# A change to a kernel

A Trainium2 kernel in raw Bass. Each change is traced through the code before it is run; then its result is given, and at the end why.

## The inputs

From the reference program:

~~~python
D_MODEL = 1024
BATCH = 1
SEQ = 2048
DEPTH = 2
N_A_LAYERS = DEPTH // 2
N_B_LAYERS = DEPTH - N_A_LAYERS
CONV_WIDTH = 3
N_HEADS = 8
HEAD_DIM = 64
ATT_WIDTH = N_HEADS * HEAD_DIM
Q_BLOCK = 128
RMS_EPS = 1e-6
DEPTH_2 = 1
D_MIX = 1024
POOL_WINDOWS = (2, 4, 8, 16)
POOL_WIDTH = 512
POOL_GROUP = POOL_WIDTH // len(POOL_WINDOWS)
N_KV_HEADS = 2
ATTN_WIDTH = N_HEADS * HEAD_DIM
KV_WIDTH = N_KV_HEADS * HEAD_DIM
N_IDX_HEADS = 8
IDX_DIM = 64
TOPK_MAX = 256
ROPE_THETA = 10000.0
EPS = 1e-6
SPLITS = (POOL_WIDTH, POOL_WIDTH, ATTN_WIDTH, KV_WIDTH, KV_WIDTH, ATTN_WIDTH,
          N_IDX_HEADS * IDX_DIM, IDX_DIM, N_IDX_HEADS)
D_IN_PROJ = 2888
_drawn_inputs = setup_inputs
def setup_inputs(seed=0):
    out = dict(first_inputs(seed))
    for name, value in second_inputs(seed + 1).items():
        if name != "x":
            out[name + "_2"] = value
    return out
def setup_inputs(seed=0):
    import zlib
    import numpy as np
    out = dict(_drawn_inputs(seed))
    spreads = {}
    factors = {'norm_kv': 6.591, 'norm_b': 6.823, 'b_ada_2': 5.373, 'q_norm_w_2': 8.0, 'k_norm_w_2': 8.0}
    for name, (base, spread) in spreads.items():
        noise = np.random.default_rng([zlib.crc32(name.encode()), seed]).standard_normal(out[name].shape)
        drawn = base * np.exp(spread * noise) if base else spread * noise
        out[name] = __import__('jax').numpy.asarray(drawn.astype(out[name].dtype))
    for name, factor in factors.items():
        out[name] = (out[name] * factor).astype(out[name].dtype)
    return out
~~~

## The kernel

This version passes the check below. Parts that the changes do not touch are left out, as marked.

~~~python
import concourse.bass as bass
import numpy as np
from concourse import mybir
from contextlib import ExitStack, contextmanager
F32 = mybir.dt.float32
F32R = mybir.dt.float32r
ALU = mybir.AluOpType
ACT = mybir.ActivationFunctionType
P = 128
SEQ, DM = 2048, 1024
TILES = SEQ // P
KC = DM // P
NT = SEQ // 512
EPS = 1e-6
class Alloc:
    def __init__(self, nc, ctx):
        self.nc, self.ctx = nc, ctx
    def sb(self, name, shape, dt=F32):
        return self.ctx.enter_context(self.nc.sbuf_tensor("s_" + name, shape, dt))
    def ps(self, name, shape, dt=F32):
        return self.ctx.enter_context(self.nc.psum_tensor("p_" + name, shape, dt))
# ... lines 22 to 25 left out
        al = Alloc(nc, ctx)
# ... lines 27 to 97 left out
        al = Alloc(nc, ctx)
        raw = al.sb("mx_raw", [P, 4, KC, P])
# ... lines 100 to 105 left out
        ps = [al.ps(f"mx_ps{s}", [P, SEQ]) for s in range(2)]
        ORDER = (1, 2, 3, 0)
        w_in = [sem(f"mx_w_in{j}") for j in range(4)]
        cw_in, hi_done, lo_done, product = sem("mx_cw_in"), sem("mx_hi_done"), sem("mx_lo_done"), sem("mx_product")
# ... lines 110 to 189 left out
        al = Alloc(nc, ctx)
# ... lines 191 to 213 left out
        product, added, squared, rooted = sem("oa_product"), sem("oa_added"), sem("oa_squared"), sem("oa_rooted")
# ... lines 215 to 263 left out
            def leave(t, j):
                act.wait_ge(transposed, t + 3)
                act.wait_ge(t_out[j], (t - j) * 8 + 16)
                nc.scalar.activation(stage[:, j], pt[j][:], ACT.Copy).then_inc(staged, 1)
                act.wait_ge(staged, t + 1)
                act.dma_start(xn_v[bass.ds(t, 1)].rearrange("a p k n -> (a p) k n"), stage[:, j]).then_inc(t_out[j], 16)
# ... lines 270 to 345 left out
def phase_project(nc, sem, pre, weights, norms, xt_hi, xt_lo, out_t, xt_src=None):
    with ExitStack() as ctx:
        al = Alloc(nc, ctx)
        raw = al.sb(pre + "_raw", [P, 2, KC, P])
# ... lines 350 to 353 left out
        scale = al.sb(pre + "_scale", [P, len(weights), KC])
        ps = [al.ps(f"{pre}_ps{j}", [P, SEQ]) for j in range(2)]
# ... lines 356 to 359 left out
        x_hi, x_lo, product, staged = sem(pre + "_x_hi"), sem(pre + "_x_lo"), sem(pre + "_product"), sem(pre + "_staged")
        w_v, base, blocks, tails = [], [], [], []
        at = 0
# ... lines 363 to 446 left out
            def leave(b, j, cols):
                dve.wait_ge(product, b + 3)
                dve.wait_ge(out_done[j], (b - j) * 8 + 16)
                nc.vector.tensor_copy(stage[0:cols, j], ps[j][0:cols, :]).then_inc(staged, 1)
# ... lines 451 to 485 left out
HD = 64
HEADS = 8
CHUNK = 1024
# ... lines 489 to 495 left out
    FAR = -float(2 ** 100)
# ... lines 497 to 504 left out
        al = Alloc(nc, ctx)
        k_raw = al.sb("st_k_raw", [P, 2, SEQ])
        q_raw = al.sb("st_q_raw", [P, 2, SEQ])
        v_raw = al.sb("st_v_raw", [P, SEQ])
# ... lines 509 to 514 left out
        arg = al.sb("st_arg", [P, 2, CHUNK])
        prob = al.sb("st_prob", [P, 2, 512])
# ... lines 517 to 521 left out
        turn = [al.ps(f"st_turn{j}", [P, 512]) for j in range(2)]
        o_ps = [al.ps(f"st_o{j}", [HD, P]) for j in range(2)]
        k_in, q_in, v_in = sem("st_k_in"), sem("st_q_in"), sem("st_v_in")
# ... lines 525 to 529 left out
        turned, p_ready, weighed = sem("st_turned"), sem("st_p_ready"), sem("st_weighed")
        o_left, o_out = sem("st_o_left"), sem("st_o_out")
        rows = kvqg_t.rearrange("(w b p) t -> w b p t", w=4, p=P)
# ... lines 533 to 608 left out
                def leave(u):
                    qb, s = units[u][:2]
                    done = last_of.index(u)
                    dve.wait_ge(weighed, i * G + (g_base[u] + len(groups[u]) + 2))
                    nc.vector.tensor_copy(o_sb[:, s, qb * P:qb * P + P], o_ps[done % 2][:]).then_inc(o_left, 1)
# ... lines 614 to 690 left out
def phase_modulation(nc, sem, c_in, w_ada, b_ada, norm_w, shift, scale_w, gate_row):
    PARTS = 2
    W = 3 * DM // PARTS
    with ExitStack() as ctx:
        al = Alloc(nc, ctx)
# ... lines 696 to 699 left out
        bias = al.sb("mo_bias", [P, 3 * DM])
        norm_b = al.sb("mo_norm", [P, DM])
        mod = al.sb("mo_mod", [P, 3 * DM])
        ps = [al.ps(f"mo_ps{j}", [P, W]) for j in range(PARTS)]
        w_in = [sem(f"mo_w_in{j}") for j in range(4)]
        c_ready, wide, rows_in, used, added, done = (sem("mo_c_ready"), sem("mo_wide"), sem("mo_rows_in"), sem("mo_used"),
# ... lines 706 to 708 left out
        STEPS = PARTS * KC
# ... lines 710 to 748 left out
def phase_out_b(nc, sem, x1, o_t, kvqg_t, w_out_b, norm_f, shift, scale_w, ident, xf, xt_hi, xt_lo):
    AC = HEADS * HD // P
    with ExitStack() as ctx:
        al = Alloc(nc, ctx)
# ... lines 753 to 775 left out
        product, added, squared, rooted, inverted = sem("ob_product"), sem("ob_added"), sem("ob_squared"), sem("ob_rooted"), sem("ob_inverted")
        normed, scaled, shifted, transposed, hi_done, lo_done = (sem("ob_normed"), sem("ob_scaled"), sem("ob_shifted"), sem("ob_transposed"),
# ... lines 778 to 816 left out
        def _(act):
# ... lines 818 to 839 left out
            def leave(t, j):
                act.wait_ge(transposed, t + 3)
                nc.scalar.activation(xt_hi[:, :, bass.ds(t * P, P)], pt[j][:], ACT.Copy).then_inc(hi_done, 1)
# ... lines 843 to 856 left out
        def _(dve):
# ... lines 858 to 868 left out
            def invert(n, j):
                dve.wait_ge(rooted, n + 1)
                nc.vector.reciprocal(rinv[:, 4 * j:4 * j + 1], root[:, 4 * j:4 * j + 1]).then_inc(inverted, 1)
                dve.wait_ge(inverted, n + 1)
            def add(t, j):
# ... lines 874 to 936 left out
WINDOWS = (2, 4, 8, 16)
HALO = max(WINDOWS)
IDX_HEADS = 8
TOP = 256
KV_HEADS = 2
ROW_U, ROW_GP, ROW_Q, ROW_K, ROW_V, ROW_GA, ROW_QI, ROW_KI, ROW_WI = (int(r) for r in np.cumsum([0, 512, 512, 512, 128, 128, 512, 512, 64]))
D_PROJ = ROW_WI + IDX_HEADS
ROT_Q, ROT_K, ROT_QI, ROT_KI, ROT_ROWS = 0, 512, 640, 1152, 1216
def phase_pool_rope(nc, sem, p_t, w_pool, pool_scale, q_norm, k_norm, cos_t, sin_t, inv_count, mix_t, rot_t):
    WIDTHS = len(WINDOWS)
# ... lines 947 to 949 left out
    with ExitStack() as ctx:
        al = Alloc(nc, ctx)
# ... lines 952 to 954 left out
        scale = al.sb("pr_scale", [P, WIDTHS])
# ... lines 956 to 965 left out
        ps = [al.ps(f"pr_ps{j}", [P, SEQ]) for j in range(2)]
        const_in, ones_ready, done = sem("pr_const_in"), sem("pr_ones_ready"), sem("pr_chain")
# ... lines 968 to 976 left out
        def _(sp):
            def load(n):
                row, rows, _, _ = rotated[n]
# ... lines 980 to 991 left out
            with nc.allow_non_contiguous_dma(reason="a few vectors, once"):
                sp.dma_start(scale[:], pool_scale.rearrange("(g p) -> p g", p=P)).then_inc(const_in, 16)
                for n in range(NORMED):
                    w = (q_norm if n < 4 else k_norm).rearrange("(p a) -> p a", a=1)
                    for at in range(0, P, 32):
                        half = at % HD
# ... lines 998 to 1038 left out
        def _(dve):
            count = [0]
            def then(ins):
                count[0] += 1
                ins.then_inc(done, 1)
                dve.wait_ge(done, count[0])
            def rotate(n):
                _, rows, norm, _ = rotated[n]
# ... lines 1047 to 1065 left out
                nc.vector.tensor_tensor(a, a, r, ALU.mult).then_inc(turned, 1)
            def window(g):
# ... lines 1068 to 1085 left out
                nc.vector.scalar_tensor_tensor(other[:, 2 * HALO:], now[:, 2 * HALO:], 1.0 / w, u[:, HALO:],
                                               ALU.mult, ALU.subtract).then_inc(pooled, 1)
            def mix(g):
                dve.wait_ge(mixed, g + 1)
                nc.vector.tensor_scalar(u[:], ps[1][:], scale[:, g:g + 1], None, ALU.mult).then_inc(u_ready, 1)
# ... lines 1091 to 1099 left out
        def _(pe):
# ... lines 1101 to 1108 left out
            def pool_mix(g):
                last = sums[1] if WINDOWS[g].bit_length() % 2 == 0 else sums[0]
# ... lines 1111 to 1113 left out
                ins.then_inc(mixed, 1)
            pe.wait_ge(const_in, N_CONST)
            for n in range(len(rotated)):
                if n < 2 * WIDTHS and n % 2 == 0:
# ... lines 1118 to 1139 stand in the diff
            for m, (at, n) in enumerate(parts(qb)):
                number[kind, qb, h, m] = len(products)
                products.append((kind, qb, h, m, at, n))
    group_at, n_groups = {}, 0
    for qb in blocks:
        for h in range(HEADS):
            group_at[qb, h] = n_groups
# ... lines 1147 to 1162 stand in the diff
        qi_two = al.sb("sa_qi_two", [P, 2, HEADS, P], F32R)
# ... lines 1164 to 1176 stand in the diff
        bit_f = al.sb("sa_bit_f", [P, BITS])
        pref = al.sb("sa_pref", [P, 1], mybir.dt.int32)
        flip = al.sb("sa_flip", [P, 1], mybir.dt.int32)
        cand = al.sb("sa_cand", [P, 1], mybir.dt.int32)
# ... lines 1181 to 1189 stand in the diff
        qi_in = [sem(f"sa_qi_in{j}") for j in range(2)]
# ... lines 1191 to 1197 stand in the diff
        q_v = rot_t[ROT_Q:ROT_Q + 512, :].rearrange("(h d) (t n) -> t d h n", d=HD, n=P)
        o_v = mix_t[POOL:, :].rearrange("(h d) (t n) -> t d h n", d=HD, n=P)
        key_rows = [(ROT_KI, ki_hi[:], ki_lo[:])] + [(ROT_K + HD * g, k_hi[:, g], k_lo[:, g]) for g in range(KV_HEADS)]
        block = ctx.enter_context(nc.Block())
        def left(eng, n):
            kind, qb, h, m, _, _ = products[n]
            if kind == "index":
                eng.wait_ge(relu_done, relus[qb, h, m] + 1)
            else:
                eng.wait_ge(masked, masks[qb, h, m] + 1)
# ... lines 1208 to 1220 stand in the diff
                for half in range(2):
# ... lines 1222 to 1235 stand in the diff
                sp.wait_ge(o_out[j], 16 * (TILES // 2))
        @block.gpsimd
        def _(pool):
# ... lines 1239 to 1246 stand in the diff
                    assert qb < 2
                    nc.gpsimd.memset(bias[:, qb, 0:keys(qb)], 0.0).then_inc(ones_set, 1)
                    pool.wait_ge(ones_set, qb + 2)
                    own = bias[:, qb, qb * P:qb * P + P]
                    nc.gpsimd.affine_select(out=own, in_=own, compare_op=ALU.is_ge, fill=FAR, base=0,
                                            pattern=[[-1, P]], channel_multiplier=1).then_inc(causal, 1)
        @block.scalar
# ... lines 1254 to 1262 stand in the diff
                j = qb % 2
                act.wait_ge(q_in[j], 32 * (qb // 2 + 1))
                if qb >= 2:
                    act.wait_ge(product, number["attend", qb - 2, HEADS - 1, len(parts(qb - 2)) - 1] + 1)
                nc.scalar.activation(q_two[:, j], q_raw[:, j], ACT.Copy, scale=HD ** -0.5).then_inc(q_hi, 1)
            for n, (_, hi, _) in enumerate(key_rows):
# ... lines 1269 to 1275 stand in the diff
                                 scale=HD ** -0.5 * IDX_HEADS ** -0.5).then_inc(wi_left, 1)
            for g in range(TILES // 4):
                act.wait_ge(v_turned, g + 1)
                for kv in range(KV_HEADS):
# ... lines 1280 to 1285 stand in the diff
                        split_q(qb + 1)
                    for h in range(HEADS):
                        for m, (at, n) in enumerate(parts(qb)):
                            r = relus[qb, h, m]
                            act.wait_ge(product, number[kind, qb, h, m] + 1)
                            if r >= 2:
                                act.wait_ge(scored, r - 1)
                            nc.scalar.activation(relu[:, r % 2, 0:n], pr[number[kind, qb, h, m] % 2][:, 0:n], ACT.Relu).then_inc(relu_done, 1)
# ... lines 1294 to 1316 stand in the diff
                dve.wait_ge(q_hi, qb + 1)
                flat = lambda t: t[HD:P, j].rearrange("p h n -> p (h n)")
                nc.vector.scalar_tensor_tensor(flat(q_two), flat(q_raw), HD ** -0.5, flat(q_two).bitcast(F32),
                                               ALU.mult, ALU.subtract).then_inc(q_lo, 1)
            def add_scores(qb):
                for h in range(HEADS):
# ... lines 1323 to 1427 stand in the diff
            for t in range(TILES):
                ins = nc.tensor.transpose(turn[0][:, t * IDX_HEADS:(t + 1) * IDX_HEADS], wi_raw[:, t * P:t * P + P], ident[0:IDX_HEADS, 0:IDX_HEADS])
            ins.then_inc(wi_turned, 1)
            for g in range(TILES // 4):
                if g == 1:
                    pe.wait_ge(wi_left, 1)
                if g >= 2:
                    pe.wait_ge(v_left, g - 1)
                for t in range(4):
                    ins = nc.tensor.transpose(turn[(g + 1) % 2][:, t * P:t * P + P], v_raw[:, (g * 4 + t) * P:(g * 4 + t + 1) * P], ident[:])
                ins.then_inc(v_turned, 1)
            pe.wait_ge(key_lo, len(key_rows))
            pe.wait_ge(v_left, TILES // 4)
            pe.wait_ge(ones_set, 1)
# ... lines 1442 to 1448 stand in the diff
                kv = h // (HEADS // KV_HEADS)
                for g, w in quads(at, width):
                    hi, lo = (ki_hi[:, g:g + w], ki_lo[:, g:g + w]) if kind == "index" else (k_hi[:, kv, g:g + w], k_lo[:, kv, g:g + w])
                    nc.tensor.matmul(pr[n % 2][:, g - at:g - at + w], q, hi, start=True, stop=False)
                    ins = nc.tensor.matmul(pr[n % 2][:, g - at:g - at + w], q, lo, start=False, stop=True)
                ins.then_inc(product, 1)
            def weigh(qb, h, m):
                n = keys(qb)
                t = qb * HEADS + h
                at, w = quads(0, n)[m]
                g = group_at[qb, h] + m
                if m == 0 and t >= 2:
                    pe.wait_ge(o_ready, t - 1)
                pe.wait_ge(p_ready, g + 1)
                for c in range(0, w, P):
                    ins = nc.tensor.matmul(o_ps[t % 2][:], v_one[:, (at + c) // P, h // (HEADS // KV_HEADS), :], prob[:, g % 2, c:c + P],
                                           start=at + c == 0, stop=at + c + P == n)
                ins.then_inc(weighed, 1)
            def turn_one(qb, h, m):
# ... lines 1468 to 1474 stand in the diff
                    ins = nc.tensor.transpose(turn[g % 2][:, c:c + P], arg[:, h % 2, at + c:at + c + P], ident[:])
                ins.then_inc(turned, 1)
            for kind, qb in order:
                first = number[kind, qb, 0, 0]
                each = len(parts(qb))
                if kind == "index":
# ... lines 1481 to 1486 stand in the diff
                    if h + 1 < HEADS:
                        for m in range(each):
                            scores(first + (h + 1) * each + m)
# ... lines 1490 to 1495 left out
def phase_out_2(nc, sem, xf, mix_t, p_t, w_out, gate_row, out):
    with ExitStack() as ctx:
        al = Alloc(nc, ctx)
# ... lines 1499 to 1514 left out
        m_hi_done, m_lo_done, product, scaled, added = sem("oc_m_hi"), sem("oc_m_lo"), sem("oc_product"), sem("oc_scaled"), sem("oc_added")
# ... lines 1516 to 1594 left out
        def _(pe):
# ... lines 1596 to 1600 left out
            with pe.Fori(0, PAIRS) as i:
                for j in range(2):
# ... lines 1603 to 1610 left out
                    ins.then_inc(product, 1)
def program(nc, a):
    def dram(name, shape):
        return nc.dram_tensor(name, shape, F32, kind="Internal").ap()
    y_t, x1, xn_t, kvqg_t = dram("d_y_t", [DM, SEQ]), dram("d_x1", [SEQ, DM]), dram("d_xn_t", [DM, SEQ]), dram("d_kvqg_t", [4 * 512, SEQ])
    o_t, gate_row, xf = dram("d_o_t", [512, SEQ]), dram("d_gate_row", [DM]), dram("d_xf", [SEQ, DM])
    p_t, rot_t, mix_t = dram("d_p_t", [D_PROJ, SEQ]), dram("d_rot_t", [ROT_ROWS, SEQ]), dram("d_mix_t", [DM, SEQ])
# ... lines 1618 to 1620 left out
        def sem(name):
            taken.append(nc.alloc_semaphore(name=name))
            return taken[-1]
# ... lines 1624 to 1626 left out
    def halves(ctx, name):
        al = Alloc(nc, ctx)
        return al.sb(name + "_hi", [P, KC, SEQ], F32R), al.sb(name + "_lo", [P, KC, SEQ], F32R)
    with ExitStack() as ctx:
        ident = Alloc(nc, ctx).sb("ident", [P, P])
        with ExitStack() as inner:
            xt = halves(inner, "h_a")
            with semaphores() as sem:
                phase_norm_x(nc, sem, a["x"][0], a["norm_a"][0], ident, *xt)
            with semaphores() as sem:
                phase_mixer(nc, sem, a["w_in_a"][0], a["conv_a"][0], *xt, y_t)
        with semaphores() as sem:
            phase_out_a(nc, sem, a["x"][0], a["w_out_a"][0], y_t, ident, x1, xn_t)
        with ExitStack() as inner, semaphores() as sem:
            phase_project(nc, sem, "pb", [a["w_kv"], a["w_in_b"][0]], [a["norm_kv"], a["norm_b"][0]], *halves(inner, "h_b"), kvqg_t, xn_t)
        with semaphores() as sem:
            phase_stick(nc, sem, kvqg_t, o_t, ident)
        with ExitStack() as inner:
            xt = halves(inner, "h_2")
            with ExitStack() as rows:
# ... lines 1647 to 1650 left out
                with semaphores() as sem:
                    phase_out_b(nc, sem, x1, o_t, kvqg_t, a["w_out_b"][0], a["norm_f"], shift, scale_w, ident, xf, *xt)
            with semaphores() as sem:
                phase_project(nc, sem, "p2", [a["w_in_2"][0]], [None], *xt, p_t)
        with semaphores() as sem:
# ... lines 1656 to 1662 stand in the diff
          "norm_w_2", "w_ada_2", "b_ada_2", "w_in_2", "q_norm_w_2", "k_norm_w_2", "w_pool_2", "pool_scale_2", "w_out_2")
def shape_constants():
    half = HD // 2
    freqs = np.float32(10000.0) ** (-np.arange(half, dtype=np.float32) / np.float32(half))
    angle = (np.arange(SEQ, dtype=np.float32)[:, None] * freqs[None, :]).astype(np.float32).T
    cos, sin = np.cos(angle), np.sin(angle)
# ... lines 1669 to 1675 stand in the diff
    nc = bacc.Bacc("TRN2", target_bir_lowering=False, num_devices=1)
    arrays = {name: np.ascontiguousarray(inputs[name]) for name in INPUTS}
    arrays.update(shape_constants())
# ... lines 1679 to 1683 left out
~~~

## The check

Each version is built for the chip and then run in the instruction-level simulator with its race detector on. The run must end, and the outputs must be finite and agree with the reference within bounds. A version can fail by a data race, a semaphore race, a deadlock, NaN or inf, wrong values, a read of memory that it has not written, or a refusal by the build. The simulator fills memory that was never written with NaN and refuses most reads of bytes that still belong to an earlier tile.

## Change 1, to the kernel above

~~~diff
--- before.py
+++ after.py
@@ -1118,22 +1118,28 @@
                     pool_mix(n // 2)
                 if n < NORMED:
                     sum_squares(n)
-def phase_select_attend(nc, sem, p_t, rot_t, bit_int, bit_val, mix_t, ident):
+def phase_select_attend(nc, sem, p_t, rot_t, bit_int, bit_val, half_powers, rank_row, mix_t, ident):
     CHUNK = 1024
     FAR = -1e30
     LOWEST = -3e38
     BITS = 31
+    STEPS = 12
+    BEST = 8
+    REPAIR = 4 * BITS + 11
     blocks = range(TILES)
     selecting = [qb for qb in blocks if P * (qb + 1) > TOP]
+    first_selecting = selecting[0]
     def keys(qb):
         return P * (qb + 1)
     def parts(qb):
         return [(at, min(CHUNK, keys(qb) - at)) for at in range(0, keys(qb), CHUNK)]
     def quads(at, n):
         return [(g, min(512, at + n - g)) for g in range(at, at + n, 512)]
-    order = [("index", 0)]
+    def place_of(qb):
+        return qb - first_selecting
+    order = []
     for qb in blocks:
-        order += ([("index", qb + 1)] if qb + 1 < TILES else []) + [("attend", qb)]
+        order += ([("index", qb + 1)] if qb + 1 in selecting else []) + [("attend", qb)]
     number, products = {}, []
     for kind, qb in order:
         for h in range(HEADS):
@@ -1147,16 +1153,14 @@
             n_groups += len(quads(0, keys(qb)))
     relus, masks = {}, {}
     for kind, qb, h, m, _, _ in products:
-        (relus if kind == "index" else masks)[qb, h, m] = len(relus if kind == "index" else masks)
+        kept_in = relus if kind == "index" else masks
+        kept_in[qb, h, m] = len(kept_in)
     with ExitStack() as ctx:
         al = Alloc(nc, ctx)
         ki_hi = al.sb("sa_ki_hi", [P, SEQ], F32R)
         ki_lo = al.sb("sa_ki_lo", [P, SEQ], F32R)
         k_hi = al.sb("sa_k_hi", [P, KV_HEADS, SEQ], F32R)
         k_lo = al.sb("sa_k_lo", [P, KV_HEADS, SEQ], F32R)
-        raw = al.sb("sa_raw", [P, SEQ])
-        v_raw = al.sb("sa_v_raw", [P, SEQ])
-        wi_raw = al.sb("sa_wi_raw", [IDX_HEADS, SEQ])
         v_one = al.sb("sa_v_one", [P, TILES, KV_HEADS, P])
         w_idx = al.sb("sa_w_idx", [P, TILES, IDX_HEADS])
         qi_raw = al.sb("sa_qi_raw", [P, 2, HEADS, P])
@@ -1164,13 +1168,15 @@
         q_raw = al.sb("sa_q_raw", [P, 2, HEADS, P])
         q_two = al.sb("sa_q_two", [P, 2, HEADS, P], F32R)
         relu = al.sb("sa_relu", [P, 2, CHUNK])
-        score = al.sb("sa_score", [P, SEQ])
+        score = al.sb("sa_score", [P, 2, SEQ])
         tied = al.sb("sa_tied", [P, SEQ])
         place = al.sb("sa_place", [P, SEQ])
+        raw, v_raw, wi_raw = score[:, 1], place, tied[0:IDX_HEADS]
         bias = al.sb("sa_bias", [P, 2, SEQ])
         arg = al.sb("sa_arg", [P, 2, SEQ])
         prob = al.sb("sa_prob", [P, 2, 512])
         top = al.sb("sa_top", [P, 2, 2])
+        minus_top = al.sb("sa_minus_top", [P, 2])
         denom = al.sb("sa_denom", [HD, 2, P])
         o_sb = al.sb("sa_o", [HD, 2, HEADS, P])
         bit_i = al.sb("sa_bit_i", [P, BITS], mybir.dt.int32)
@@ -1181,9 +1187,23 @@
         kept = al.sb("sa_kept", [P, 1], mybir.dt.int32)
         thr = al.sb("sa_thr", [P, 1], mybir.dt.int32)
         count = al.sb("sa_count", [P, 8])
+        edge = al.sb("sa_edge", [P, 3])
+        halves = al.sb("sa_halves", [P, STEPS])
+        width = al.sb("sa_width", [P, STEPS])
+        guess = al.sb("sa_guess", [P, 1])
+        go_up = al.sb("sa_go_up", [P, 1])
+        ranks = al.sb("sa_ranks", [P, BEST + 1])
+        short = al.sb("sa_short", [P, 1])
+        is_rank = al.sb("sa_is_rank", [P, BEST + 1])
+        best = al.sb("sa_best", [P, BEST + 1])
+        cut = al.sb("sa_cut", [P, 1])
+        bad = al.sb("sa_bad", [P, 1])
+        n_bad = al.sb("sa_n_bad", [1, 1], mybir.dt.int32)
         pr = [al.ps(f"sa_pr{j}", [P, CHUNK]) for j in range(2)]
         turn = [al.ps(f"sa_turn{j}", [P, 512]) for j in range(2)]
-        o_ps = [al.ps(f"sa_o{j}", [P, P]) for j in range(2)]
+        o_both = al.ps("sa_o", [P, 2, P])
+        o_ps = [o_both[:, j] for j in range(2)]
+        bad_ps = al.ps("sa_bad_sum", [1, 1])
         raw_in, vw_in, bits_in = sem("sa_raw_in"), sem("sa_vw_in"), sem("sa_bits_in")
         key_hi, key_lo, ones_set = sem("sa_key_hi"), sem("sa_key_lo"), sem("sa_ones_set")
         v_turned, v_left, wi_turned, wi_left = sem("sa_v_turned"), sem("sa_v_left"), sem("sa_wi_turned"), sem("sa_wi_left")
@@ -1191,7 +1211,8 @@
         q_in = [sem(f"sa_q_in{j}") for j in range(2)]
         qi_hi, qi_lo, q_hi, q_lo = sem("sa_qi_hi"), sem("sa_qi_lo"), sem("sa_q_hi"), sem("sa_q_lo")
         product, relu_done, scored, causal = sem("sa_product"), sem("sa_relu_done"), sem("sa_scored"), sem("sa_causal")
-        step, selected, masked, shifted = sem("sa_step"), sem("sa_selected"), sem("sa_masked"), sem("sa_shifted")
+        ranged, step, selected, repaired = sem("sa_ranged"), sem("sa_step"), sem("sa_selected"), sem("sa_repaired")
+        bad_summed, bad_read, masked, negated, raised = sem("sa_bad_summed"), sem("sa_bad_read"), sem("sa_masked"), sem("sa_negated"), sem("sa_raised")
         turned, p_ready, weighed, o_ready, o_out = sem("sa_turned"), sem("sa_p_ready"), sem("sa_weighed"), sem("sa_o_ready"), [sem(f"sa_o_out{j}") for j in range(2)]
         inverted = sem("sa_inverted")
         qi_v = rot_t[ROT_QI:ROT_QI + 512, :].rearrange("(h d) (t n) -> t d h n", d=HD, n=P)
@@ -1208,13 +1229,15 @@
         @block.sync
         def _(sp):
             def load_q(qb):
-                j = qb % 2
                 if qb >= 2:
-                    sp.wait_ge(qi_lo, qb - 1)
                     sp.wait_ge(q_lo, qb - 1)
                 for half in range(2):
-                    sp.dma_start(qi_raw[half * HD:half * HD + HD, j], qi_v[qb]).then_inc(qi_in[j], 16)
-                    sp.dma_start(q_raw[half * HD:half * HD + HD, j], q_v[qb]).then_inc(q_in[j], 16)
+                    sp.dma_start(q_raw[half * HD:half * HD + HD, qb % 2], q_v[qb]).then_inc(q_in[qb % 2], 16)
+            def load_qi(qb):
+                if place_of(qb) >= 2:
+                    sp.wait_ge(qi_lo, place_of(qb) - 1)
+                for half in range(2):
+                    sp.dma_start(qi_raw[half * HD:half * HD + HD, qb % 2], qi_v[qb]).then_inc(qi_in[qb % 2], 16)
             for n, (row, _, _) in enumerate(key_rows):
                 if n:
                     sp.wait_ge(key_lo, n)
@@ -1222,14 +1245,18 @@
                     sp.dma_start(raw[half * HD:half * HD + HD], rot_t[row:row + HD, :]).then_inc(raw_in, 16)
                 if n == 0:
                     load_q(0)
-                    sp.dma_start(wi_raw[:], p_t[ROW_WI:ROW_WI + IDX_HEADS, :]).then_inc(vw_in, 16)
+                    load_qi(first_selecting)
+                    sp.dma_start(wi_raw, p_t[ROW_WI:ROW_WI + IDX_HEADS, :]).then_inc(vw_in, 16)
                     sp.dma_start(v_raw[:], p_t[ROW_V:ROW_V + P, :]).then_inc(vw_in, 16)
-                    sp.dma_start(bit_i[:], bit_int.partition_broadcast(P)).then_inc(bits_in, 16)
-                    sp.dma_start(bit_f[:], bit_val.partition_broadcast(P)).then_inc(bits_in, 16)
+                    for to, rows in ((bit_i, bit_int), (bit_f, bit_val), (halves, half_powers), (ranks, rank_row)):
+                        sp.dma_start(to[:], rows.partition_broadcast(P)).then_inc(bits_in, 16)
             load_q(1)
+            load_qi(first_selecting + 1)
             for qb in blocks:
                 if qb + 2 < TILES:
                     load_q(qb + 2)
+                if first_selecting + qb + 2 < TILES:
+                    load_qi(first_selecting + qb + 2)
                 sp.wait_ge(o_ready, HEADS * (qb + 1))
                 sp.dma_start(o_v[qb], o_sb[:, qb % 2]).then_inc(o_out[qb % 2], 16)
             for j in range(2):
@@ -1239,8 +1266,8 @@
             nc.gpsimd.memset(v_one[:, :, :, HD:], 1.0).then_inc(ones_set, 1)
             for qb in blocks:
                 if qb in selecting:
-                    pool.wait_ge(scored, HEADS * sum(len(parts(b)) for b in range(qb + 1)))
-                    own = score[:, qb * P:qb * P + P]
+                    pool.wait_ge(ranged, 2 * (place_of(qb) + 1))
+                    own = score[:, qb % 2, qb * P:qb * P + P]
                     nc.gpsimd.affine_select(out=own, in_=own, compare_op=ALU.is_ge, fill=LOWEST, base=0,
                                             pattern=[[-1, P]], channel_multiplier=1).then_inc(causal, 1)
                 else:
@@ -1254,9 +1281,9 @@
         def _(act):
             nc.scalar.preload_act_table(ACT.Exp)
             def split_q(qb):
-                j = qb % 2
-                act.wait_ge(qi_in[j], 32 * (qb // 2 + 1))
-                if qb >= 2:
+                j, i = qb % 2, place_of(qb)
+                act.wait_ge(qi_in[j], 32 * (i // 2 + 1))
+                if i >= 2:
                     act.wait_ge(product, number["index", qb - 2, HEADS - 1, len(parts(qb - 2)) - 1] + 1)
                 nc.scalar.activation(qi_two[:, j], qi_raw[:, j], ACT.Copy).then_inc(qi_hi, 1)
             def split_q_attend(qb):
@@ -1269,7 +1296,7 @@
                 act.wait_ge(raw_in, 32 * (n + 1))
                 nc.scalar.activation(hi, raw[:], ACT.Copy).then_inc(key_hi, 1)
                 if n == 0:
-                    split_q(0)
+                    split_q(first_selecting)
                     split_q_attend(0)
             act.wait_ge(wi_turned, 1)
             nc.scalar.activation(w_idx[:], turn[0][:, 0:TILES * IDX_HEADS].rearrange("p (t h) -> p t h", h=IDX_HEADS), ACT.Copy,
@@ -1280,6 +1307,11 @@
                     ins = nc.scalar.activation(v_one[:, g * 4:g * 4 + 4, kv, 0:HD],
                                                turn[(g + 1) % 2][:].rearrange("p (t k d) -> p t k d", k=KV_HEADS, d=HD)[:, :, kv], ACT.Copy)
                 ins.then_inc(v_left, 1)
+            def raise_e(qb, h):
+                t = qb * HEADS + h
+                act.wait_ge(negated, t + 1)
+                row = arg[:, h % 2, 0:keys(qb)]
+                nc.scalar.activation(row, row, ACT.Exp, bias=minus_top[:, h % 2:h % 2 + 1]).then_inc(raised, 1)
             for kind, qb in order:
                 if kind == "index":
                     if qb + 1 < TILES:
@@ -1294,23 +1326,27 @@
                     continue
                 if qb + 1 < TILES:
                     split_q_attend(qb + 1)
+                raise_e(qb, 0)
                 for h in range(HEADS):
+                    if h + 1 < HEADS:
+                        raise_e(qb, h + 1)
                     for m, (_, w) in enumerate(quads(0, keys(qb))):
                         g = group_at[qb, h] + m
                         act.wait_ge(turned, g + 1)
                         if g >= 2:
                             act.wait_ge(weighed, g - 1)
-                        nc.scalar.activation(prob[:, g % 2, 0:w], turn[g % 2][:, 0:w], ACT.Exp).then_inc(p_ready, 1)
+                        nc.scalar.activation(prob[:, g % 2, 0:w], turn[g % 2][:, 0:w], ACT.Copy).then_inc(p_ready, 1)
         @block.vector
         def _(dve):
             steps = [0]
-            def then(ins):
+            def mark(ins):
                 steps[0] += 1
                 ins.then_inc(step, 1)
+            def last_step():
                 dve.wait_ge(step, steps[0])
             def split_q(qb):
                 j = qb % 2
-                dve.wait_ge(qi_hi, qb + 1)
+                dve.wait_ge(qi_hi, place_of(qb) + 1)
                 nc.vector.tensor_tensor(qi_two[HD:P, j], qi_raw[HD:P, j], qi_two[HD:P, j].bitcast(F32), ALU.subtract).then_inc(qi_lo, 1)
             def split_q_attend(qb):
                 j = qb % 2
@@ -1323,105 +1359,204 @@
                     for m, (at, n) in enumerate(parts(qb)):
                         r = relus[qb, h, m]
                         dve.wait_ge(relu_done, r + 1)
-                        w = w_idx[:, qb, h:h + 1]
+                        w, s = w_idx[:, qb, h:h + 1], score[:, qb % 2, at:at + n]
                         if h == 0:
-                            if r and m == 0:
-                                dve.wait_ge(scored, r)
-                            ins = nc.vector.tensor_scalar(score[:, at:at + n], relu[:, r % 2, 0:n], w, None, ALU.mult)
+                            ins = nc.vector.tensor_scalar(s, relu[:, r % 2, 0:n], w, None, ALU.mult)
                         else:
                             dve.wait_ge(scored, r + 1 - len(parts(qb)))
-                            ins = nc.vector.scalar_tensor_tensor(score[:, at:at + n], relu[:, r % 2, 0:n], w, score[:, at:at + n], ALU.mult, ALU.add)
+                            ins = nc.vector.scalar_tensor_tensor(s, relu[:, r % 2, 0:n], w, s, ALU.mult, ALU.add)
                         ins.then_inc(scored, 1)
-            def select(qb):
+            def take_range(qb):
+                s = score[:, qb % 2, 0:keys(qb)]
+                dve.wait_ge(scored, relus[qb, HEADS - 1, len(parts(qb)) - 1] + 1)
+                last_step()
+                nc.vector.tensor_reduce(edge[:, 0:1], s, mybir.AxisListType.X, ALU.min).then_inc(ranged, 1)
+                nc.vector.tensor_reduce(edge[:, 1:2], s, mybir.AxisListType.X, ALU.max).then_inc(ranged, 1)
+                dve.wait_ge(ranged, 2 * (place_of(qb) + 1))
+                mark(nc.vector.tensor_tensor(edge[:, 2:3], edge[:, 1:2], edge[:, 0:1], ALU.subtract))
+                last_step()
+                mark(nc.vector.tensor_scalar(width[:], halves[:], edge[:, 2:3], None, ALU.mult))
+                mark(nc.vector.scalar_tensor_tensor(guess[:], edge[:, 2:3], 0.5, edge[:, 0:1], ALU.mult, ALU.add))
+            def count_at_guess(qb):
                 n = keys(qb)
-                s, eq, pl, b = score[:, 0:n], tied[:, 0:n], place[:, 0:n], bias[:, qb % 2, 0:n]
                 dve.wait_ge(causal, qb + 1)
-                then(nc.vector.tensor_scalar(eq, s, 0.0, None, ALU.is_ge, ALU.add, accum_out=count[:, 0:1]))
-                then(nc.vector.tensor_scalar(flip[:], count[:, 0:1], float(TOP), -1.0, ALU.is_ge, ALU.add))
+                last_step()
+                mark(nc.vector.tensor_scalar(tied[:, 0:n], score[:, qb % 2, 0:n], guess[:, 0:1], None, ALU.is_ge, ALU.add, accum_out=count[:, 0:1]))
+            def decide(k):
+                last_step()
+                mark(nc.vector.tensor_scalar(go_up[:], count[:, 0:1], float(TOP), width[:, k:k + 1], ALU.is_ge, ALU.mult))
+            def move(k):
+                last_step()
+                if k + 1 < STEPS:
+                    mark(nc.vector.scalar_tensor_tensor(guess[:], go_up[:], width[:, k + 1:k + 2], guess[:], ALU.subtract, ALU.add))
+                else:
+                    mark(nc.vector.tensor_tensor(best[:, 0:1], go_up[:], guess[:], ALU.add))
+            def count_above(qb):
+                n = keys(qb)
+                last_step()
+                mark(nc.vector.tensor_scalar(tied[:, 0:n], score[:, qb % 2, 0:n], best[:, 0:1], None, ALU.is_ge, ALU.add, accum_out=count[:, 1:2]))
+            def drop_above(qb):
+                n = keys(qb)
+                last_step()
+                mark(nc.vector.scalar_tensor_tensor(place[:, 0:n], tied[:, 0:n], LOWEST, score[:, qb % 2, 0:n], ALU.mult, ALU.add))
+            def find_short():
+                mark(nc.vector.tensor_scalar(short[:], count[:, 1:2], -1.0, float(TOP), ALU.mult, ALU.add))
+            def best_below(qb):
+                last_step()
+                mark(nc.vector.max(best[:, 1:], place[:, 0:keys(qb)]))
+                mark(nc.vector.tensor_scalar(is_rank[:], ranks[:], short[:, 0:1], None, ALU.is_equal))
+            def pick():
+                last_step()
+                mark(nc.vector.tensor_tensor(is_rank[:], is_rank[:], best[:], ALU.mult))
+            def find_cut():
+                last_step()
+                mark(nc.vector.tensor_reduce(cut[:], is_rank[:], mybir.AxisListType.X, ALU.add))
+            def count_selected(qb):
+                n = keys(qb)
+                last_step()
+                mark(nc.vector.tensor_scalar(tied[:, 0:n], score[:, qb % 2, 0:n], cut[:, 0:1], None, ALU.is_ge, ALU.add, accum_out=count[:, 2:3]))
+            def set_bias(qb):
+                n = keys(qb)
+                if qb >= 2:
+                    dve.wait_ge(masked, masks[qb - 2, HEADS - 1, len(parts(qb - 2)) - 1] + 1)
+                mark(nc.vector.tensor_scalar(bias[:, qb % 2, 0:n], score[:, qb % 2, 0:n], cut[:, 0:1], FAR, ALU.is_lt, ALU.mult))
+                last_step()
+                nc.vector.tensor_scalar(bad[:], count[:, 2:3], float(TOP), None, ALU.not_equal).then_inc(selected, 1)
+            def repair(qb):
+                n = keys(qb)
+                s, eq, pl, b = score[:, qb % 2, 0:n], tied[:, 0:n], place[:, 0:n], bias[:, qb % 2, 0:n]
+                done = [REPAIR * place_of(qb)]
+                def then(ins):
+                    done[0] += 1
+                    ins.then_inc(repaired, 1)
+                    dve.wait_ge(repaired, done[0])
+                then(nc.vector.tensor_scalar(eq, s, 0.0, None, ALU.is_ge, ALU.add, accum_out=count[:, 3:4]))
+                then(nc.vector.tensor_scalar(flip[:], count[:, 3:4], float(TOP), -1.0, ALU.is_ge, ALU.add))
                 then(nc.vector.memset(pref[:], 0))
-                before = steps[0]
+                before = done[0]
                 with dve.Fori(0, BITS) as i:
-                    nc.vector.tensor_scalar(cand[:], pref[:], bit_i[:, bass.ds(i, 1)], flip[:, 0:1], ALU.bitwise_or, ALU.bitwise_xor).then_inc(step, 1)
-                    dve.wait_ge(step, i * 4 + (before + 1))
-                    nc.vector.tensor_scalar(eq, s, cand[:].bitcast(F32), None, ALU.is_ge, ALU.add, accum_out=count[:, 0:1]).then_inc(step, 1)
-                    dve.wait_ge(step, i * 4 + (before + 2))
-                    nc.vector.tensor_scalar(kept[:], count[:, 0:1], float(TOP), bit_f[:, bass.ds(i, 1)], ALU.is_ge, ALU.mult).then_inc(step, 1)
-                    dve.wait_ge(step, i * 4 + (before + 3))
-                    nc.vector.tensor_tensor(pref[:], pref[:], kept[:], ALU.bitwise_or).then_inc(step, 1)
-                    dve.wait_ge(step, i * 4 + (before + 4))
-                steps[0] = before + 4 * BITS
+                    nc.vector.tensor_scalar(cand[:], pref[:], bit_i[:, bass.ds(i, 1)], flip[:, 0:1], ALU.bitwise_or, ALU.bitwise_xor).then_inc(repaired, 1)
+                    dve.wait_ge(repaired, i * 4 + (before + 1))
+                    nc.vector.tensor_scalar(eq, s, cand[:].bitcast(F32), None, ALU.is_ge, ALU.add, accum_out=count[:, 3:4]).then_inc(repaired, 1)
+                    dve.wait_ge(repaired, i * 4 + (before + 2))
+                    nc.vector.tensor_scalar(kept[:], count[:, 3:4], float(TOP), bit_f[:, bass.ds(i, 1)], ALU.is_ge, ALU.mult).then_inc(repaired, 1)
+                    dve.wait_ge(repaired, i * 4 + (before + 3))
+                    nc.vector.tensor_tensor(pref[:], pref[:], kept[:], ALU.bitwise_or).then_inc(repaired, 1)
+                    dve.wait_ge(repaired, i * 4 + (before + 4))
+                done[0] = before + 4 * BITS
                 then(nc.vector.tensor_tensor(thr[:], pref[:], flip[:], ALU.bitwise_xor))
                 t = thr[:].bitcast(F32)
-                nc.vector.tensor_scalar(eq, s, t, None, ALU.is_gt, ALU.add, accum_out=count[:, 4:5]).then_inc(step, 1)
-                steps[0] += 1
-                dve.wait_ge(step, steps[0])
+                then(nc.vector.tensor_scalar(eq, s, t, None, ALU.is_gt, ALU.add, accum_out=count[:, 4:5]))
                 then(nc.vector.tensor_scalar(count[:, 5:6], count[:, 4:5], -1.0, float(TOP), ALU.mult, ALU.add))
                 then(nc.vector.tensor_scalar(eq, s, t, None, ALU.is_equal))
                 then(nc.vector.tensor_tensor_scan(pl, eq, eq, 0.0, ALU.add, ALU.bypass))
                 then(nc.vector.scalar_tensor_tensor(pl, pl, count[:, 5:6], eq, ALU.is_le, ALU.mult))
                 then(nc.vector.scalar_tensor_tensor(pl, s, t, pl, ALU.is_gt, ALU.add))
-                if qb >= 2:
-                    last = masks[qb - 2, HEADS - 1, len(parts(qb - 2)) - 1]
-                    dve.wait_ge(masked, last + 1)
-                nc.vector.tensor_scalar(b, pl, -1.0, -FAR, ALU.add, ALU.mult).then_inc(selected, 1)
-            def attend(qb):
-                n = keys(qb)
-                if qb in selecting:
-                    dve.wait_ge(selected, selecting.index(qb) + 1)
-                else:
+                nc.vector.tensor_scalar(b, pl, -1.0, -FAR, ALU.add, ALU.mult).then_inc(repaired, 1)
+                assert done[0] + 1 == REPAIR * (place_of(qb) + 1)
+            def check_selection(qb):
+                dve.wait_ge(bad_summed, place_of(qb) + 1)
+                nc.vector.tensor_copy(n_bad[:], bad_ps[:]).then_inc(bad_read, 1)
+                dve.wait_ge(bad_read, place_of(qb) + 1)
+                rows = dve.value_load(n_bad[0:1, 0:1], min_val=0, max_val=P)
+                with dve.If(rows != 0):
+                    repair(qb)
+                with dve.If(rows == 0):
+                    dve.sem_inc(repaired, REPAIR)
+                dve.wait_ge(repaired, REPAIR * (place_of(qb) + 1))
+            def attend(qb, nxt):
+                n, each = keys(qb), len(parts(qb))
+                heads = qb * HEADS
+                if qb not in selecting:
                     dve.wait_ge(causal, qb + 1)
-                heads = qb * HEADS
-                def mask(h):
-                    j = h % 2
-                    if heads + h >= 2:
+                def mask(h, m):
+                    j, (at, w) = h % 2, parts(qb)[m]
+                    if m == 0 and heads + h >= 2:
                         dve.wait_ge(turned, group_at[divmod(heads + h - 1, HEADS)])
-                        dve.wait_ge(shifted, heads + h - 1)
-                    for m, (at, w) in enumerate(parts(qb)):
-                        p = number["attend", qb, h, m]
-                        dve.wait_ge(product, p + 1)
-                        before = FAR
-                        if m:
-                            dve.wait_ge(masked, masks[qb, h, m - 1] + 1)
-                            before = top[:, j, m - 1:m]
-                        nc.vector.tensor_tensor_reduce(out=arg[:, j, at:at + w], in0=pr[p % 2][:, 0:w], in1=bias[:, qb % 2, at:at + w], scale=1.0,
-                                                       scalar=before, op0=ALU.add, op1=ALU.max, accum_out=top[:, j, m:m + 1]).then_inc(masked, 1)
-                    dve.wait_ge(masked, masks[qb, h, len(parts(qb)) - 1] + 1)
-                    nc.vector.tensor_scalar(arg[:, j, 0:n], arg[:, j, 0:n], top[:, j, len(parts(qb)) - 1:len(parts(qb))], None,
-                                            ALU.subtract).then_inc(shifted, 1)
-                def leave(h):
+                    p = number["attend", qb, h, m]
+                    dve.wait_ge(product, p + 1)
+                    before = FAR
+                    if m:
+                        dve.wait_ge(masked, masks[qb, h, m - 1] + 1)
+                        before = top[:, j, m - 1:m]
+                    nc.vector.tensor_tensor_reduce(out=arg[:, j, at:at + w], in0=pr[p % 2][:, 0:w], in1=bias[:, qb % 2, at:at + w], scale=1.0,
+                                                   scalar=before, op0=ALU.add, op1=ALU.max, accum_out=top[:, j, m:m + 1]).then_inc(masked, 1)
+                def negate(h):
+                    dve.wait_ge(masked, masks[qb, h, each - 1] + 1)
+                    nc.vector.tensor_scalar(minus_top[:, h % 2:h % 2 + 1], top[:, h % 2, each - 1:each], -1.0, None, ALU.mult).then_inc(negated, 1)
+                def invert(h):
                     t = heads + h
                     dve.wait_ge(weighed, group_at[qb, h] + len(quads(0, n)))
-                    if h == 0 and qb >= 2:
-                        dve.wait_ge(o_out[qb % 2], 16 * (qb // 2))
                     if t >= 2:
                         dve.wait_ge(o_ready, t - 1)
                     nc.vector.reciprocal(denom[:, t % 2], o_ps[t % 2][HD:P, :]).then_inc(inverted, 1)
+                def divide(h):
+                    t = heads + h
+                    if h == 0 and qb >= 2:
+                        dve.wait_ge(o_out[qb % 2], 16 * (qb // 2))
                     dve.wait_ge(inverted, t + 1)
                     nc.vector.tensor_tensor(o_sb[:, qb % 2, h, :], o_ps[t % 2][0:HD, :], denom[:, t % 2], ALU.mult).then_inc(o_ready, 1)
-                mask(0)
+                for m in range(each):
+                    mask(0, m)
+                negate(0)
                 for h in range(HEADS):
+                    halvings = range(2 * h, min(2 * h + 2, STEPS)) if nxt else range(0)
+                    last_two = HEADS - 2 if nxt else HEADS
+                    if halvings:
+                        count_at_guess(nxt)
+                    if h == last_two:
+                        count_above(nxt)
+                    if h == last_two + 1:
+                        best_below(nxt)
                     if h + 1 < HEADS:
-                        mask(h + 1)
-                    leave(h)
+                        mask(h + 1, 0)
+                    if halvings:
+                        decide(halvings[0])
+                    if h == last_two:
+                        drop_above(nxt)
+                        find_short()
+                    if h == last_two + 1:
+                        pick()
+                        find_cut()
+                    if h + 1 < HEADS:
+                        for m in range(1, each):
+                            mask(h + 1, m)
+                        negate(h + 1)
+                    if halvings:
+                        move(halvings[0])
+                    if h == last_two + 1:
+                        count_selected(nxt)
+                    invert(h)
+                    if halvings:
+                        count_at_guess(nxt)
+                    divide(h)
+                    if halvings:
+                        decide(halvings[1])
+                        move(halvings[1])
+                if nxt:
+                    set_bias(nxt)
+            assert 2 * (HEADS - 2) == STEPS
             for n, (_, hi, lo) in enumerate(key_rows):
                 dve.wait_ge(key_hi, n + 1)
                 nc.vector.tensor_tensor(lo, raw[:], hi.bitcast(F32), ALU.subtract).then_inc(key_lo, 1)
                 if n == 0:
-                    split_q(0)
+                    split_q(first_selecting)
                     split_q_attend(0)
-            dve.wait_ge(bits_in, 32)
+            dve.wait_ge(bits_in, 64)
             dve.wait_ge(wi_left, 1)
+            dve.wait_ge(v_left, TILES // 4)
             for kind, qb in order:
                 if kind == "index":
                     if qb + 1 < TILES:
                         split_q(qb + 1)
                     add_scores(qb)
-                    if qb in selecting:
-                        select(qb)
-                else:
-                    if qb + 1 < TILES:
-                        split_q_attend(qb + 1)
-                    attend(qb)
+                    take_range(qb)
+                    continue
+                if qb + 1 < TILES:
+                    split_q_attend(qb + 1)
+                if qb in selecting:
+                    check_selection(qb)
+                attend(qb, qb + 1 if qb + 1 in selecting else None)
         @block.tensor
         def _(pe):
             pe.wait_ge(vw_in, 32)
@@ -1442,7 +1577,7 @@
             def scores(n):
                 kind, qb, h, m, at, width = products[n]
                 if h == 0 and m == 0:
-                    pe.wait_ge(qi_lo if kind == "index" else q_lo, qb + 1)
+                    pe.wait_ge(*((qi_lo, place_of(qb) + 1) if kind == "index" else (q_lo, qb + 1)))
                 if n >= 2:
                     left(pe, n - 2)
                 q = (qi_two if kind == "index" else q_two)[:, qb % 2, h, :]
@@ -1468,7 +1603,7 @@
                 at, w = quads(0, keys(qb))[m]
                 g = group_at[qb, h] + m
                 if m == 0:
-                    pe.wait_ge(shifted, qb * HEADS + h + 1)
+                    pe.wait_ge(raised, qb * HEADS + h + 1)
                 if g >= 2:
                     pe.wait_ge(p_ready, g - 1)
                 for c in range(0, w, P):
@@ -1481,6 +1616,11 @@
                     for n in range(HEADS * each):
                         scores(first + n)
                     continue
+                if qb in selecting:
+                    pe.wait_ge(selected, place_of(qb) + 1)
+                    if place_of(qb):
+                        pe.wait_ge(bad_read, place_of(qb))
+                    nc.tensor.matmul(bad_ps[:], bad[:], v_one[:, 0, 0, HD:HD + 1], start=True, stop=True).then_inc(bad_summed, 1)
                 for m in range(each):
                     scores(first + m)
                 for h in range(HEADS):
@@ -1656,7 +1796,7 @@
             phase_pool_rope(nc, sem, p_t, a["w_pool_2"][0], a["pool_scale_2"][0], a["q_norm_w_2"][0], a["k_norm_w_2"][0],
                             a["cos_t"], a["sin_t"], a["inv_count"], mix_t, rot_t)
         with semaphores() as sem:
-            phase_select_attend(nc, sem, p_t, rot_t, a["bit_int"], a["bit_val"], mix_t, ident)
+            phase_select_attend(nc, sem, p_t, rot_t, a["bit_int"], a["bit_val"], a["half_powers"], a["rank_row"], mix_t, ident)
         with semaphores() as sem:
             phase_out_2(nc, sem, xf, mix_t, p_t, a["w_out_2"][0], gate_row, a["out"][0])
 INPUTS = ("x", "norm_a", "w_in_a", "conv_a", "w_out_a", "norm_kv", "w_kv", "norm_b", "w_in_b", "w_out_b", "norm_f", "c_2",
@@ -1669,7 +1809,8 @@
     counts = np.minimum(np.arange(1, HALO + 1)[None, :], np.array(WINDOWS)[:, None]).astype(np.float32)
     bits = (1 << np.arange(30, -1, -1)).astype(np.int32)
     return {"cos_t": np.tile(cos, (4, 1)).astype(np.float32), "sin_t": np.concatenate([-sin, sin, -sin, sin]).astype(np.float32),
-            "inv_count": (np.float32(1) / counts).astype(np.float32), "bit_int": bits, "bit_val": bits.astype(np.float32)}
+            "inv_count": (np.float32(1) / counts).astype(np.float32), "bit_int": bits, "bit_val": bits.astype(np.float32),
+            "half_powers": (np.float32(0.5) ** np.arange(1, 13)).astype(np.float32), "rank_row": np.arange(9, dtype=np.float32)}
 def kernel(**inputs):
     import concourse.bacc as bacc
     from concourse.bass_utils import run_bass_kernel_spmd
~~~

### Trace

1. Hunks in order.
- Signature and constants: `STEPS = 12`, `BEST = 8`, `REPAIR = 135`; `order` keeps index blocks 2..15 only.
- Allocation: `raw`, `v_raw`, `wi_raw` become views of `score[:, 1]`, `place`, `tied[0:8]`; `score` gets two slots; small tiles are added.
- PSUM: `o_ps` becomes two halves of `o_both` [P, 2, P]; `bad_ps` is new.
- Semaphores: `ranged`, `repaired`, `bad_summed`, `bad_read`, `negated`, `raised` added, `shifted` removed.
- SP: `load_qi` split off; `bits_in` totals 64.
- Pool: waits on `ranged`.
- ACT: `raise_e` does Exp in place on `arg`; `prob` is filled by Copy.
- DVE: bisection interleaved into `attend`; `repair` under `If`.
- PE: new waits, a matmul into `bad_ps`.
- Host: two constant rows.

2. PSUM space. `pr` is 2 × 4096 B = 4 banks, `turn` 2 banks, 6 in all. `o_both` holds 2 × 128 × 4 = 1024 B per partition and `bad_ps` 4 B. The total fits in 8 banks. `o_ps[0]` is bytes 0..511 and `o_ps[1]` bytes 512..1023 of one tensor, so both lie in one 2 KiB bank, where before they were separate tensors.

3. Can PE write one half while DVE reads the other? `weigh` writes `o_ps[t % 2][:]` on all 128 partitions. Its waits are `pe.wait_ge(o_ready, t - 1)` for `m == 0 and t >= 2`, and `pe.wait_ge(p_ready, g + 1)`.
- For qb = 0 each head has one group, so g = t.
- `invert(0)` waits `weighed >= 1`, then reads `o_ps[0][64:128]`; `divide(0)` reads `o_ps[0][0:64]` and raises `o_ready` to 1.
- `weigh` for t = 1 has no `o_ready` wait and needs only `p_ready >= 2`.
- That count comes from `turned >= 2`, which needs `raised >= 2`, which needs `negated >= 2`. `negate(1)` is issued on DVE before `invert(0)`.
- So no wait links the matmul into `o_ps[1]` to the reads of `o_ps[0]`.

4. Later trips. At t = 2, `o_ready >= 1` covers `divide(0)`, the same half, but not `invert(1)` or `divide(1)`, which read `o_ps[1]`. At t = 64 the wait is 63, covering heads up to 62; at t = 127 it is 126, covering up to 125. Head t − 1 is never covered. The lines of the PE loop that call `weigh` are left out; they are unchanged and the printed `weigh` carries the waits. The Trainium skill, page "PSUM — Partial Sum Buffer", states that a TensorE write and a VectorE read in one bank and quadrant collide even at disjoint columns. The matmul covers all four quadrants and the two reads cover 0–1 and 2–3. This is an unordered bank conflict on every pair of consecutive heads.

5. Do the written-bits break accumulation in the shared bank? The groups run one after another on PE: `start=at + c == 0` for head t + 1 clears bits only after head t has issued its last matmul, and the same page says the flag clears bits, not data. Values of head t survive. `bad_ps` uses `start=True` between blocks, with no group open.

6. `bad_ps`. The matmul waits `selected >= place_of(qb) + 1` and `bad_read >= place_of(qb)`; the copy waits `bad_summed`. For qb = 2, `selected` rises in `set_bias(2)`, after `divide(7)` of block 1 in DVE order. `bad` is rewritten in `set_bias(3)`, after `check_selection(2)` waited `bad_summed >= 1`. Operands: `bad` [128, 1], ones column [128, 1], covered by `ones_set >= 1`. The counts agree.

7. Aliases. Is `score[:, 1]` overwritten while `raw` is live? It is first written as a score in `add_scores(3)`, behind DVE's waits on `relu_done`, which lead back through `product` to PE's wait for DVE's three `key_lo` subtracts, and ACT's copies precede those through `key_hi`. `place` and `tied` are first written in attend 1, after `dve.wait_ge(wi_left, 1)` and `dve.wait_ge(v_left, 4)`, which follow PE's transposes through `wi_turned` and `v_turned`. Those two waits close the aliases of `place` and `tied`.

8. Order and `qi` pipeline. `order` is attend 0, index 2, attend 1, index 3, attend 2, … , attend 15.
- SP loads qi 2 and 3 up front; at qb = 0 it runs `load_q(2)` (`q_lo >= 1`) and `load_qi(4)` (`qi_lo >= 1`). Both are met by the prologue splits.
- At qb = 1, `load_qi(5)` needs `qi_lo >= 2`, given by `split_q(3)` at index 2, which needs `qi_in[1] >= 32`.
- `split_q(4)` on ACT waits `qi_in[0] >= 64` and the last index product of block 2.
- The last load is qb = 11, `load_qi(15)`.
No cycle forms.

9. `causal` and `ranged`. Pool gives 1 and 2 for the bias slots, then waits `ranged >= 2` for block 2 and gives 3. `count_at_guess(2)` waits `causal >= 3`. `take_range` waits `ranged >= 2` itself before the subtract. For block 15 the values are 28 and 16. Both reductions finish before Pool rewrites the diagonal.

10. `arg` and `minus_top`. `mask(h, 0)` waits `turned >= group_at[t - 1]`, so all transposes of head t − 2 are done; those waited on `raised >= t - 1`, so the Exp that read `minus_top[:, h % 2]` is complete before `negate(h)` rewrites it. `raise_e` waits `negated`, which followed `masked`. On ACT, `raise_e(qb, h + 1)` needs `mask(h + 1)`, issued before `invert(h)`, needing, of the transposes, only those of head h − 1. This resolves.

11. Step chain. `halvings` covers h = 0..5, steps 0..11; h = 6 counts and drops; h = 7 picks. `width[:, k + 1]` stops at index 11. `best[:, 0:1]` comes from `move(11)`, `best[:, 1:]` from `max`. `find_short` follows the `last_step()` in `drop_above`, which covers `count[:, 1:2]`. `set_bias` writes `bias` after the wait in `count_selected`, and its own `last_step()` covers `count[:, 2:3]` and `bias`.

12. `REPAIR`: 3 + 124 + 7 `then` calls = 134, plus the final increment = 135 = 4·31 + 11. Both branches reach 135 × (place + 1). Whether the builder accepts `sem_inc` of 135, `value_load` and `If` here, the Trainium skill does not say.

13. Selection values. The guess starts at the midpoint; `go_up − width[k+1] + guess` moves ±width[k+1]. The last move gives an upper bound, `short` picks a rank 0..8, and any row whose count is not 256 triggers `repair`. Masked entries sum to at worst `LOWEST` plus a modest score, since entries that Pool filled with `LOWEST` have `tied = 0`; these stay finite.

14. SBUF. `raw`, `v_raw` and `wi_raw` free 24 KiB, `score` adds 8 KiB; usage falls.

15. Weighing. Counts, aliases and values close. A refusal of the new control-flow calls is possible but rests on nothing printed. The shared bank of `o_both` leaves PE's write of one half unordered against DVE's read of the other from heads 0 and 1 of block 0 onward, before any `If` runs. The forecast is a data race through a PSUM bank conflict.

Verdict before the run: it fails with a data race (chance of passing: 14 in 100).

### Result

The version failed with a data race.

~~~text
PsumBankConflict: PSUM bank conflict (core 0): PE WRITE(p_sa_o) and the earlier DVE READ(p_sa_o) both use PSUM bank 6, partitions 64-95, and nothing orders them: the earlier instruction is DVE instruction #1481 and engine PE is only synchronized with DVE instructions through #1480.
Prior Instruction I-9065 : DVE Reciprocal wait:S[sa_o_ready]>=5 out=[dt.float32@s_sa_denom_set:[[256, 64], [1, 128]]] in=[dt.float32@p_sa_o_set+16384:[[256, 64], [1, 128]]]  update:S[sa_inverted]++1
Current Instruction I-13709 :  PE Matmult wait:S[sa_p_ready]>=8 out=[dt.float32@p_sa_o_set+128:[[256, 128], [1, 128]]] in=[dt.float32@s_sa_prob_set+512:[[1024, 128], [1, 128]], dt.float32@s_sa_v_one_set+128:[[4096, 128], [1, 128]]] start_tensor_calc=True stop_tensor_calc=True tile_size=(128, 128) tile_position=(0, 0)  update:S[sa_weighed]++1
~~~

## Trying a fix

Steps 3 and 4 found this fault. The Reciprocal waiting `sa_o_ready` >= 5 is `invert(6)` of block 0, in the half `o_ps[0]`; the Matmult waiting `sa_p_ready` >= 8 is head 7's `weigh`, at +128 in `o_ps[1]`. Both are bank 6.

~~~diff
--- before.py
+++ after.py
@@ -1202,7 +1202,6 @@
         pr = [al.ps(f"sa_pr{j}", [P, CHUNK]) for j in range(2)]
         turn = [al.ps(f"sa_turn{j}", [P, 512]) for j in range(2)]
-        o_both = al.ps("sa_o", [P, 2, P])
-        o_ps = [o_both[:, j] for j in range(2)]
-        bad_ps = al.ps("sa_bad_sum", [1, 1])
+        o_ps = [al.ps(f"sa_o{j}", [P, P]) for j in range(2)]
+        bad_ps = o_ps[0][0:1, 0:1]
         raw_in, vw_in, bits_in = sem("sa_raw_in"), sem("sa_vw_in"), sem("sa_bits_in")
         key_hi, key_lo, ones_set = sem("sa_key_hi"), sem("sa_key_lo"), sem("sa_ones_set")
~~~

Separate `o_ps` tensors passed before the change, and with `pr` and `turn` fill 8 banks, so `bad_ps` borrows a corner of `o_ps[0]`. Its matmul follows `selected`, raised after `divide(7)` of the previous block; the copy finishes under `bad_read` before `mask(0, 0)`, `negate(0)`, `raised`, and so before the next `weigh`. The `If` with `sem_inc`, `value_load` or another hidden race remains the main risk. Chance of passing: 73 in 100.

The patched version passed the check.

The pass bears out the shared bank as the fault and shows no second one behind it. The patch cures it: consecutive heads again use separate tensors, and `bad_ps` rests on waits that the change already had. It gives up the merge into `o_both` and the separate tensor for `bad_ps`. Another place was `weigh`, with `pe.wait_ge(o_ready, t)` from t = 1 (not run), which would give up such overlap as the other waits leave between one head's reads and the next head's matmuls. The patched version was not run on a chip.

## Why change 1 failed

The rule comes from the Trainium skill, page "PSUM — Partial Sum Buffer": a TensorE write and a VectorE read in one bank and quadrant collide even at disjoint columns. Before the change the same waits were enough, because `sa_o0` and `sa_o1` kept consecutive heads apart. By that page a chip on which the two overlap ends the run with status 1004, and colliding reads mostly return wrong data (not run).

The trace in hindsight. Steps 2 to 4 decided it: one bank for both halves, and a wait in `weigh` that stops one head short. The message names heads 6 and 7 of block 0, a later pair than step 15's "heads 0 and 1"; an earlier unordered pair should have been reported first, so those pairs were most likely ordered. ACT issues `raise_e` of head t + 1 before the Copy that raises `p_ready` for head t, on which `weigh` waits; its wait on `negated` leads back to `negate(t + 1)`, which DVE issues after `divide(t - 1)`, and head 7 has no next head in its block.

Step 3's "no wait links", step 4's "every pair of consecutive heads" and step 15's "from heads 0 and 1" are therefore too broad: they did not weigh the whole chain behind the wait of `weigh` on `p_ready`, which holds what ACT had waited for before its Copy. Step 12's doubt about `value_load`, `If` and `sem_inc` is settled for the build, which accepted them; the patched version keeps them and the other counts, and passed in the simulator.

To carry over. When two alternating PSUM buffers are merged into one tensor to free a bank, check whether both slots fall in one 2 KiB bank and share a quadrant; a wait that skips one trip (`o_ready >= t - 1`) covers the last use of the same slot but not that of the other slot, and unless another wait covers that use, the PE write can meet the DVE read of the other slot.
